# A change to a kernel

A Trainium2 kernel in Tile. Each change is traced through the code before it is run; then its result is given, and at the end why.

## The inputs

From the reference program:

~~~python
D_MODEL = 1024
BATCH = 1
SEQ = 1024
DEPTH = 2
CHUNK = 64
Q_BLOCK = 128
A_WIDTH = D_MODEL // 2
CONV_WIDTH = 31
B_WIDTH = D_MODEL // 2
LRU_BLOCKS = 8
LRU_BLOCK_DIM = B_WIDTH // LRU_BLOCKS
LRU_CONV_WIDTH = 4
LRU_C = 8.0
IN_WIDTH = 2 * A_WIDTH + 2 * B_WIDTH
DIFF_HEADS = D_MODEL // 128
DIFF_HEAD_DIM = 64
DIFF_V_DIM = 2 * DIFF_HEAD_DIM
QK_WIDTH = DIFF_HEADS * 2 * DIFF_HEAD_DIM
V_WIDTH = DIFF_HEADS * DIFF_V_DIM
ROPE_THETA = 10000.0
D_FF = ((8 * D_MODEL // 3 + 255) // 256) * 256
LN_EPS = 1e-5
DN_ALPHA = (2 * DEPTH) ** 0.25
DN_BETA = (8 * DEPTH) ** -0.25
N_EVEN = (DEPTH + 1) // 2
N_ODD = DEPTH // 2
NEG_INF = -1e30
kernel_name = 'hybrid_conv_lru_diffattn_streaming_encoder'
~~~

The reference program's inputs, by name, type and shape:

~~~text
x: float32 [1, 1024, 1024]
even_w_in: float32 [1, 1024, 2048]
even_b_in: float32 [1, 2048]
even_conv_w: float32 [1, 31, 512]
even_conv_b: float32 [1, 512]
even_cnorm_g: float32 [1, 512]
even_cnorm_b: float32 [1, 512]
even_lru_conv_w: float32 [1, 4, 512]
even_lru_conv_b: float32 [1, 512]
even_w_a: float32 [1, 8, 64, 64]
even_b_a: float32 [1, 512]
even_w_x: float32 [1, 8, 64, 64]
even_b_x: float32 [1, 512]
even_lru_lambda: float32 [1, 512]
even_w_out: float32 [1, 1024, 1024]
odd_w_qkv: float32 [1, 1024, 3072]
odd_lambda_q1: float32 [1, 64]
odd_lambda_k1: float32 [1, 64]
odd_lambda_q2: float32 [1, 64]
odd_lambda_k2: float32 [1, 64]
odd_subln_g: float32 [1, 128]
odd_w_out: float32 [1, 1024, 1024]
mix_ln_g: float32 [2, 1024]
mix_ln_b: float32 [2, 1024]
ffn_w_gate: float32 [2, 1024, 2816]
ffn_w_up: float32 [2, 1024, 2816]
ffn_w_down: float32 [2, 2816, 1024]
ffn_ln_g: float32 [2, 1024]
ffn_ln_b: float32 [2, 1024]
~~~

## The kernel

This version passes the check below. Parts that the changes do not touch are left out, as marked.

~~~python
import math
from collections import deque
import numpy as np
import concourse.bass as bass
import concourse.tile as tile
from concourse import mybir
F32 = mybir.dt.float32
F32R = mybir.dt.float32r
AF = mybir.ActivationFunctionType
ALU = mybir.AluOpType
AX = mybir.AxisListType
PSUM = bass.MemoryType.PSUM
DRAM = bass.MemoryType.DRAM
P = 128
S = 1024
D = 1024
KT = 8
HALF = 512
NPAGE = 35
MM = 215.7
PG = 1024
HALO = 32
NSMALL = 856
D_FF = 2816
NFF = D_FF // P
NCH = NFF // 2
EPS = 1e-5
ALPHA = 4 ** 0.25
LINIT = 0.8 - 0.6 * math.exp(-0.3)
NH = 8
class _Fake:
    def __getattr__(self, n):
        return self
    def __call__(self, *a, **k):
        return self
    def __getitem__(self, k):
        return self
    def __enter__(self):
        return self
    def __exit__(self, *a):
        return False
FAKE = _Fake()
class Page:
    def __init__(self, tile, r, kind, idx):
        self.tile, self.r, self.kind, self.idx = tile, r, kind, idx
class Bank:
    def __init__(self, i, ap):
        self.i, self.ap = i, ap
class Unit:
    def __init__(self, raw):
        self.raw, self.lo, self.hi = raw, None, None
SETS = {"Exp": ("exp",), "Tanh": ("exp", "sigmoid", "gelu", "silu"), "Sigmoid": ("sigmoid",), "Sqrt": ("sqrt",),
        "Gelu_apprx_tanh": ("gelu",), "Silu": ("silu",)}
class Order:
    ENGINES = ("pe", "act", "dve", "pool", "sp")
    def __init__(self, tc):
        self.tc = tc
        self.ops = []
        self.cells = {}
        self.users = {}
        self.tag_now = {}
        self.memo = {}
        self.before = {}
    def region(self, ap):
        key = (ap.offset, ap.ap, ap.name if ap.name.startswith(("SM", "PS")) else len(ap.tensor.shape) > 2)
        if ap.name.startswith("xt"):
            key += (1,)
        got = self.memo.get(key)
        if got is None:
            pat = ap.ap
            if ap.tensor.space == DRAM:
                g, pat, off, quads = 512, ap.ap, ap.offset, (0,)
            else:
# ... lines 74 to 80 left out
            starts = [off]
            run = 1
            for i, (st, n) in enumerate(pat):
                if i == len(pat) - 1 and st == 1:
                    run = n
                elif st:
                    starts = [s + st * j for s in starts for j in range(n)]
            cols = set()
            for s in starts:
                cols.update(range(s // g, (s + run - 1) // g + 1))
            if g == 512 and ap.tensor.space != DRAM:
                cols = range(min(cols), max(cols) + 1)
            got = self.memo[key] = tuple(c * 4 + q for c in cols for q in quads)
        return got
    def touch(self, i, deps, ap, write):
        name = ap.name
        if name.startswith(("in_", "out_")) or not hasattr(ap.tensor, "tag"):
            return
        tile = self.cells.get(name)
        if tile is None:
            tile = self.cells[name] = {}
            tag = ap.tensor.tag
            old = self.tag_now.get(tag)
            self.tag_now[tag] = name
            self.users[name] = set()
            if old:
                self.before[name] = old
        self.users[name].add(i)
        psum = name.startswith("PS")
        for c in self.region(ap):
            e = tile.get(c)
            if e is None:
                e = tile[c] = [None, []]
                for u in self.users.get(self.before.get(name), ()):
                    deps.setdefault(u, 0)
            if e[0] is not None and e[0] != i:
                if write:
                    deps.setdefault(e[0], 0)
                else:
                    deps[e[0]] = 1
            if write or psum:
                for r in e[1]:
                    if r != i:
                        deps.setdefault(r, 0)
                e[0], e[1] = i, []
            else:
                e[1].append(i)
    def note(self, eng, name, ins, a, k):
        i = len(self.ops)
        deps = {}
        aps = [x for x in (*a, *k.values()) if hasattr(x, "ap") and hasattr(x, "tensor")]
        out = a[0] if a else k["out"]
        outs = [out] + [k[x] for x in ("accum_out",) if x in k]
        reads = [x for x in aps if not any(x is o for o in outs)]
        for x in reads:
            self.touch(i, deps, x, False)
        for x in outs:
            self.touch(i, deps, x, True)
# ... lines 139 to 190 left out
    def lag(self, p, o, raw):
        if p.dma:
            return 1070 if o.eng == "pe" else 910
        if p.eng == o.eng:
            return (127 if p.eng == "dve" else 100 if p.eng in ("act", "pool") else 0) if raw else 0
        return {"pe": 197, "act": 140, "dve": 130, "pool": 75, "sp": 0}[p.eng] + (self.margin if o.eng == "pe" else 0)
    def solve(self):
# ... lines 198 to 219 left out
        free = dict.fromkeys(self.ENGINES, 0.0)
        ready = {e: [] for e in self.ENGINES}
        order = {e: [] for e in self.ENGINES}
# ... lines 223 to 231 left out
        while done < n:
# ... lines 233 to 274 left out
            for j, raw in succ[i]:
                est[j] = max(est[j], end + self.lag(o, ops[j], raw))
                left[j] -= 1
                if not left[j]:
                    ready[ops[j].eng].append(j)
                    dirty.add(ops[j].eng)
            done += 1
        self.total = max(free.values())
        return order
    margin = 70
    patience = 1500
    switch = 3000
    def apply(self):
        info = mybir.DependencyInfo(mybir.DependencyClass.NoSync, mybir.DependencyReason.DATA)
        for seq in self.solve().values():
            for a, b in zip(seq, seq[1:]):
                self.tc.add_manual_dep(self.ops[b].ins, self.ops[a].ins.name, info, reason="order")
        for name, old in self.before.items():
            a = self.ops[min(self.users[old], key=lambda i: self.start[i])]
            for i in self.users[name]:
                if not any(d in self.users[name] for d in self.ops[i].deps):
                    self.tc.add_manual_dep(self.ops[i].ins, a.ins.name, info, reason="page")
class Op:
    __slots__ = ("i", "ins", "eng", "deps", "cost", "table", "dma", "label")
    def __init__(self, i, ins, eng, deps):
        self.i, self.ins, self.eng, self.deps = i, ins, eng, deps
class Engine:
    def __init__(self, order, name, e):
        self.order, self.name, self.e = order, name, e
    def __getattr__(self, op):
        f = getattr(self.e, op)
        def call(*a, **k):
            r = f(*a, **k)
            self.order.note(self.name, op, r.ins, a, k)
            return r
        return call
class Core:
    def __init__(self, order, nc):
        for attr, name in (("tensor", "pe"), ("scalar", "act"), ("vector", "dve"), ("gpsimd", "pool"), ("sync", "sp")):
            setattr(self, attr, Engine(order, name, getattr(nc, attr)))
class Trunk:
    def __init__(self, tc, io, order=None, lead0=4, lead1=4, ratio1=1.75, ratio2=0.6, pool_a=9, pool_b=14):
        self.dry = order is None
        self.tc = FAKE if self.dry else tc
        self.rec = None if self.dry else Order(tc)
        self.nc = FAKE if self.dry else Core(self.rec, tc.nc)
        self.io = FAKE if self.dry else io
        self.lead0, self.lead1 = lead0, lead1
        self.ratio1, self.ratio2 = ratio1, ratio2
        self.pool_a, self.pool_b = pool_a, pool_b
        self.order = [] if self.dry else order
        self.next_use = 0
        self.next_load = 0
        self.loaded = {}
        self.live = 0
        self.cap = 4
        self.reserve = 0
        self.unsplit = 0
        self.ahead = 1
    def setup(self, sb, ps, dr):
        if self.dry:
            sb = ps = dr = FAKE
        self.sb = sb
        self.count = 0
        self.PS = ps.tile([P, 8, 512], F32, name="PS")
        self.qk_d = dr.tile([NH, 2, 2, P, S], F32, name="qk_d")
        self.v_d = dr.tile([2, S, D], F32, name="v_d")
        self.r_d = dr.tile([HALF, D], F32, name="r_d")
        self.SM = sb.tile([P, NSMALL], F32, name="SM")
        self.nsmall = 0
        self.rings = {}
        self.ident = self.small(P)
        self.nc.sync.dma_start(self.ident, self.io["eye"])
        self.free = deque(range(NPAGE))
        self.ring_h = {False: deque(), True: deque()}
        self.carved = {False: {}, True: {}}
        self.want = {False: 2, True: 3}
        self.xt = [sb.tile([P, KT * S], F32R, name=f"xt{i}") for i in range(2)]
        self.XTH, self.XTL = [x.rearrange("p (k t) -> p k t", k=KT) for x in self.xt]
        self.ring_x = deque()
        self.banks = deque(range(8))
    def small(self, n):
        self.nsmall += n
        assert self.nsmall <= NSMALL
        return self.SM[:, self.nsmall - n:self.nsmall]
    def ring(self, name, n, bufs):
        if name not in self.rings:
            self.rings[name] = [[self.small(n) for _ in range(bufs)], 0]
        r = self.rings[name]
        r[1] += 1
        return r[0][r[1] % bufs]
    def alloc(self, r=False, width=PG):
        assert self.free, "no page left"
        i = self.free.popleft()
        self.count += 1
        t = self.sb.tile([P, width], F32R if r else F32, tag=f"g{i}", name=f"g{i}_{self.count}")
        return Page(t, r, "g", i)
    def halloc(self, r=False):
        ring, carved = self.ring_h[r], self.carved[r]
        if not ring or (len(carved) < self.want[r] and len(self.free) > self.reserve):
            g = self.alloc(r)
            carved[g.idx] = [Page(g.tile[:, i * HALF:(i + 1) * HALF], r, "h", g.idx) for i in range(2)]
            ring.extend(carved[g.idx])
        return ring.popleft()
    def xalloc(self):
        return self.ring_x.popleft() if self.ring_x else self.halloc(True)
    def lend(self):
        for i in range(16):
            t = self.xt[i // 8][:, (i % 8) * S + HALF:(i % 8 + 1) * S]
            self.ring_x.append(Page(t, True, "x", i))
    def release(self, *pages):
        for p in pages:
            if p.kind == "g":
                self.free.append(p.idx)
            elif p.kind == "x":
                self.ring_x.append(p)
            else:
                ring, carved = self.ring_h[p.r], self.carved[p.r]
                ring.append(p)
                if len(carved) > self.want[p.r] and all(x in ring for x in carved[p.idx]):
                    for x in carved.pop(p.idx):
                        ring.remove(x)
                    self.free.append(p.idx)
    def pg(self, page):
        return page.tile.bitcast(F32) if page.r else page.tile
    def pr(self, page):
        assert page.r
        return page.tile
    def bank(self):
        i = self.banks.popleft()
        return Bank(i, self.PS[:, i, :])
    def unbank(self, *banks):
        for b in banks:
            self.banks.append(b.i)
    def unit_src(self, key):
        io = self.io
        kind = key[0]
        if kind == "win":
            return io["even_w_in"][0][:, key[1] * P:(key[1] + 1) * P], "col"
        if kind == "wout0":
            return io["even_w_out"][0][key[1] * P:(key[1] + 1) * P, :], "row"
        if kind == "gate":
            return io["ffn_w_gate"][key[1]][:, key[2] * P:(key[2] + 1) * P], "col"
        if kind == "up":
            return io["ffn_w_up"][key[1]][:, key[2] * P:(key[2] + 1) * P], "col"
        if kind == "down":
            return io["ffn_w_down"][key[1]][key[2] * P:(key[2] + 1) * P, :], "row"
        if kind == "qk":
            m, h = key[1], key[2]
            return io["odd_w_qkv"][0][:, m * D + h * P:m * D + (h + 1) * P], "col"
# ... lines 425 to 430 left out
    def load(self, key):
        nc = self.nc
        src, form = self.unit_src(key)
        u = Unit(self.alloc())
        raw = self.pg(u.raw)
        if form == "col":
            nc.sync.dma_start(raw.rearrange("p (k c) -> p k c", k=KT), src.rearrange("(k p) c -> p k c", p=P))
        elif form == "two":
            nc.sync.dma_start(raw.rearrange("p (k c) -> p k c", k=2), src.rearrange("(k p) c -> p k c", p=P))
        else:
            nc.sync.dma_start(raw, src)
        return u
    def ready(self, u):
        if u.hi is None:
            u.hi, u.lo = self.alloc(True), self.alloc(True)
            self.split(self.pr(u.hi), self.pr(u.lo), self.pg(u.raw))
            self.release(u.raw)
            self.unsplit -= 1
    def split(self, hi, lo, src):
        self.nc.scalar.copy(hi, src)
        self.nc.vector.tensor_tensor(lo, src, hi.bitcast(F32), ALU.subtract)
    def prefetch(self, n=9999):
        if self.dry:
            return
        while (self.next_load < min(n, len(self.order)) and self.live < self.cap
               and len(self.free) >= 3 + 2 * self.unsplit + self.reserve):
            self.fetch()
    def fetch(self):
        self.loaded[self.next_load] = self.load(self.order[self.next_load])
        self.next_load += 1
        self.live += 1
        self.unsplit += 1
    def get(self, *key):
        if self.dry:
            self.order.append(key)
            return FAKE
        i = self.next_use
        assert self.order[i] == key, (self.order[i], key)
        if i not in self.loaded:
            assert i == self.next_load
            self.fetch()
        self.next_use += 1
        u = self.loaded.pop(i)
        self.ready(u)
        self.prefetch()
        for n in range(i + 1, i + 1 + self.ahead):
            if n in self.loaded:
                self.ready(self.loaded[n])
        return u
    def drop(self, *units):
        if self.dry:
            return
        for u in units:
            self.release(u.lo, u.hi)
            self.live -= 1
        self.prefetch()
    def three(self, out, ah, al, bh, bl, start, stop):
        mm = self.nc.tensor.matmul
        mm(out, ah, bh, start=start, stop=False)
        mm(out, ah, bl, start=False, stop=False)
        mm(out, al, bh, start=False, stop=stop)
    def colmul(self, bank, u, h):
        self.run(self.colmul_g(bank, u, h))
    def colmul_g(self, bank, u, h):
        wh = self.pr(u.hi).rearrange("p (k c) -> p k c", k=KT)
        wl = self.pr(u.lo).rearrange("p (k c) -> p k c", k=KT)
        ts = slice(h * HALF, (h + 1) * HALF)
        for k in range(KT):
            self.three(bank.ap, wh[:, k, :], wl[:, k, :], self.XTH[:, k, ts], self.XTL[:, k, ts], k == 0, k == KT - 1)
            if k % 2:
                yield 6 * MM
    def run(self, g):
        for _ in g:
            pass
    def bcast(self, vec):
        p = self.alloc()
        self.nc.sync.dma_start(self.pg(p), vec.partition_broadcast(P))
        return p
    def layer_norm(self, r, g, b):
        nc = self.nc
        st = self.ring("st", 12, 4)
        mv = self.ring("mv", 4, 4)
        for i in range(2):
            nc.vector.bn_stats(st[:, 6 * i:6 * i + 6], r[:, i * 512:(i + 1) * 512])
        nc.vector.bn_aggr(mv[:, 0:2], st)
        nc.gpsimd.tensor_scalar(mv[:, 2:3], mv[:, 1:2], EPS, 1.0, ALU.add, ALU.mult)
        nc.gpsimd.tensor_tensor(mv[:, 3:4], mv[:, 2:3], self.mhalf, ALU.pow)
        nc.vector.scalar_tensor_tensor(r, r, mv[:, 0:1], self.pg(g), ALU.subtract, ALU.mult)
        nc.vector.scalar_tensor_tensor(r, r, mv[:, 3:4], self.pg(b), ALU.mult, ALU.add)
    def transpose_in(self, src, t):
        nc = self.nc
        for j in range(2):
            bk = self.bank()
            for i in range(4):
                k = 4 * j + i
                nc.tensor.transpose(bk.ap[:, i * P:(i + 1) * P], src[:, k * P:(k + 1) * P], self.ident)
            b3 = bk.ap.rearrange("p (k t) -> p k t", k=4)
            hi = self.XTH[:, 4 * j:4 * j + 4, t * P:(t + 1) * P]
            lo = self.XTL[:, 4 * j:4 * j + 4, t * P:(t + 1) * P]
            self.split(hi, lo, b3)
            self.unbank(bk)
    def constants(self):
        nc, io = self.nc, self.io
# ... lines 534 to 544 left out
        s1, s2 = self.pg(pa)[:, :P], self.pg(pb)[:, :P]
# ... lines 546 to 570 left out
    def vec(self, name, i=0):
        c = self.col[name] + i if not self.dry else 0
        return self.v1[:, c:c + 1]
    def mixer_constants(self):
        nc, io = self.nc, self.io
# ... lines 576 to 602 left out
        hi, lo = self.alloc(True), self.alloc(True)
# ... lines 604 to 606 left out
    def load_x(self, t, page):
        self.nc.sync.dma_start(self.pg(page), self.io["x"][0][t * P:(t + 1) * P, :])
    def glu(self, i, h, bv, bg):
        nc = self.nc
        s = self.halloc()
        nc.scalar.activation(self.pg(s), bg.ap, AF.Sigmoid, bias=self.vec("even_b_in", 4 + i))
        g = self.pg(self.Y[h][i])[:, HALO * h:HALO * h + HALF]
        nc.vector.scalar_tensor_tensor(g, bv.ap, self.vec("even_b_in", i), self.pg(s), ALU.add, ALU.mult)
        self.unbank(bv, bg)
        if h == 0:
            nc.vector.tensor_copy(self.pg(self.Y[1][i])[:, 0:HALO], g[:, HALF - HALO:HALF])
        self.release(s)
    def cv(self, h, i):
        w = HALF + HALO * h
        return self.pg(self.Y[h][i])[:, w:w + HALF]
    def xb(self, h, i):
        return self.pg(self.X[h][i])[:, 0:HALF]
    def ge(self, h, i):
        return self.pg(self.X[h][i])[:, HALF:]
# ... lines 626 to 630 left out
        def wcol(s):
            c = (30 - s) * 4 + i
            return self.v2[:, c:c + 1]
        def span(s):
            a = 0 if h else s
            return slice(a, HALF), g[:, off + a - s:off + HALF - s]
        pages = [self.cring[n % len(self.cring)] for n in range(self.cnext, self.cnext + 4)]
# ... lines 638 to 662 left out
    def conv_mean(self, h):
        nc = self.nc
        v = [self.cv(h, i) for i in range(4)]
        bm = self.bank()
        for i in range(4):
            nc.tensor.matmul(bm.ap, self.ones, v[i], start=i == 0, stop=i == 3)
        for i in range(4):
            nc.vector.tensor_sub(v[i], v[i], bm.ap)
        self.unbank(bm)
    def conv_var(self, h):
        nc = self.nc
        v = [self.cv(h, i) for i in range(4)]
        sq = [self.halloc() for _ in range(2)]
        self.bvar = self.bank()
        for i in range(4):
            q = self.pg(sq[i % 2])
            nc.scalar.activation(q, v[i], AF.Square)
            nc.tensor.matmul(self.bvar.ap, self.ones, q, start=i == 0, stop=i == 3)
        self.release(*sq)
    def conv_scale(self, h):
        nc = self.nc
        v = [self.cv(h, i) for i in range(4)]
        sd, rs = self.halloc(), self.halloc()
        nc.scalar.activation(self.pg(sd), self.bvar.ap, AF.Sqrt, bias=self.epsc)
        self.unbank(self.bvar)
        nc.vector.reciprocal(self.pg(rs), self.pg(sd))
        for i in range(4):
            nc.vector.tensor_mul(v[i], v[i], self.pg(rs))
            nc.scalar.activation(v[i], v[i], AF.Silu, bias=self.vec("even_cnorm_b", i), scale=self.vec("even_cnorm_g", i))
        self.release(sd, rs)
    def conv_out(self, h):
        ts = slice(h * HALF, (h + 1) * HALF)
        for i in range(4):
            self.split(self.XTH[:, i, ts], self.XTL[:, i, ts], self.cv(h, i))
# ... lines 697 to 699 left out
        hi, lo = self.bd
# ... lines 701 to 818 left out
        self.reserve = 0
# ... lines 820 to 843 left out
    def gate_in(self, i, h):
        u = self.get("win", 8 + i)
        bk = self.bank()
        self.colmul(bk, u, h)
        self.drop(u)
        self.nc.scalar.activation(self.ge(h, i), bk.ap, AF.Identity, bias=self.vec("even_b_in", 8 + i))
        self.unbank(bk)
    def conv_half_b(self):
        self.release(*self.cring)
        self.conv_mean(1)
        self.conv_var(1)
        self.conv_scale(1)
        self.conv_out(1)
        self.release(*self.Y[1])
    def rowmul(self, h, units, ks, first, done=None):
        nc = self.nc
        for t in range(4 * h, 4 * h + 4):
# ... lines 861 to 868 left out
            if done:
                done(t)
    def accumulate(self, t, cs, bk, first):
        nc = self.nc
        r = self.pg(self.r[t])[:, cs]
        if first:
            nc.vector.scalar_tensor_tensor(r, r, ALPHA, bk.ap, ALU.mult, ALU.add)
        else:
            nc.vector.tensor_add(r, r, bk.ap)
        self.unbank(bk)
    def layer0_out(self, h):
        for t in range(4 * h, 4 * h + 4):
            self.r[t] = self.alloc()
            self.load_x(t, self.r[t])
        parts = (0, 1) if h == 0 else (1, 0)
        for n, part in enumerate(parts):
            us = [self.get("wout0", 4 * part + i) for i in range(4)]
            def done(t):
                self.layer_norm(self.pg(self.r[t]), *self.gb)
            self.rowmul(h, us, range(4 * part, 4 * part + 4), n == 0, done if n else None)
            self.drop(*us)
    def turn(self, h):
        for t in range(4 * h, 4 * h + 4):
            self.transpose_in(self.pg(self.r[t]), t)
    def ff_up(self, h, us):
# ... lines 894 to 914 left out
        return out
    def ff_down(self, h, acts, units, first, done=None):
        n = len(acts)
        for t in range(4 * h, 4 * h + 4):
# ... lines 919 to 930 left out
        for hi, lo in acts:
            self.release(hi, lo)
    def ups(self, l, c, now=True):
        keys = [(kind, l, 2 * c + f) for f in range(2) for kind in ("gate", "up")]
        return [self.get(*k) if now else (lambda k=k: self.get(*k)) for k in keys]
    def downs(self, l, c):
        return [self.get("down", l, 2 * c + f) for f in range(2)]
    def ffn_lead(self, l, lead, hook=None):
        self.pend = None
        for c in range(lead):
            a = yield from self.ff_up(0, self.ups(l, c, False))
            if hook:
                hook(c)
            if self.pend:
                ds = self.downs(l, self.pend[0])
                yield from self.ff_down(0, self.pend[1], ds, self.pend[0] == 0)
                self.drop(*ds)
            self.pend = (c, a)
    def ffn(self, l, lead, turn_b, turn_a, done):
        run = self.run
# ... lines 951 to 981 left out
    def values(self, g, h):
        us = [self.get("v", g, u) for u in range(4)]
        for t in range(4 * h, 4 * h + 4):
            tok = slice(t * P, (t + 1) * P)
            bk = self.bank()
            for k in range(KT):
                wh = self.pr(us[k // 2].hi).rearrange("p (k c) -> p k c", k=2)[:, k % 2, :]
                wl = self.pr(us[k // 2].lo).rearrange("p (k c) -> p k c", k=2)[:, k % 2, :]
                self.three(bk.ap, self.XTH[:, k, tok], self.XTL[:, k, tok], wh, wl, k == 0, k == KT - 1)
                if k % 2:
                    yield 6 * MM
            hi, lo = self.halloc(True), self.halloc(True)
            self.split(self.pr(hi), self.pr(lo), bk.ap)
            self.unbank(bk)
            for i, x in enumerate((hi, lo)):
                self.nc.sync.dma_start(self.v_d[i, tok, g * 512:(g + 1) * 512], self.pg(x))
            self.release(hi, lo)
        self.drop(*us)
    def rope(self, h):
        nc = self.nc
        cos, sin = self.pg(self.cs[0]), self.pg(self.cs[1])
        for m in range(2):
            u = self.get("qk", m, h)
            x, rot = self.alloc(), self.alloc()
            xv, rv = self.pg(x), self.pg(rot)
            for hf in range(2):
                bk = self.bank()
                yield from self.colmul_g(bk, u, hf)
                nc.scalar.activation(xv[:, hf * HALF:(hf + 1) * HALF], bk.ap, AF.Identity, scale=1.0 if m else 0.125)
                self.unbank(bk)
            self.drop(u)
            for b in range(4):
                nc.sync.dma_start(rv[32 * b:32 * b + 32, :], xv[32 * (b ^ 1):32 * (b ^ 1) + 32, :])
            nc.gpsimd.tensor_tensor(rv, rv, sin, ALU.mult)
            nc.vector.tensor_mul(xv, xv, cos)
            nc.vector.tensor_add(xv, xv, rv)
            self.release(rot)
            for hf in range(2):
                cs = slice(hf * HALF, (hf + 1) * HALF)
                pages = self.halloc(True), self.halloc(True)
                self.split(self.pr(pages[0]), self.pr(pages[1]), xv[:, cs])
                if hf or m:
                    for i, p in enumerate(pages):
                        nc.sync.dma_start(self.qk_d[h, m, i][:, cs], self.pg(p))
                if hf:
                    self.release(*pages)
                else:
                    self.qk[h, m] = pages
            self.release(x)
    def load_qk(self, h):
        k = []
        for i in range(2):
            k.append([])
            for hf in range(2):
                p = self.xalloc()
                self.nc.sync.dma_start(self.pg(p), self.qk_d[h, 1, i][:, hf * HALF:(hf + 1) * HALF])
                k[i].append(p)
        q = []
        for i in range(2):
            p = self.xalloc()
            self.nc.sync.dma_start(self.pg(p), self.qk_d[h, 0, i][:, HALF:])
            q.append(p)
        return q, k
    def load_v(self, h, half):
        vs = []
        for i in range(2):
            vs.append([])
            for hf in range(half + 1):
                p = self.xalloc()
                self.nc.sync.dma_start(self.pg(p).rearrange("p (k c) -> p k c", k=4),
                                       self.v_d[i, hf * HALF:(hf + 1) * HALF, h * P:(h + 1) * P]
                                       .rearrange("(k p) c -> p k c", p=P))
                vs[i].append(p)
        return vs
    def scores(self, hd, pr, i):
        nc = self.nc
        qb = 2 * pr["j"] + i
        n = P * (qb + 1)
        if qb < 4:
            b = 2 * (qb % 2)
            sc = [self.PS[:, b + m, :] for m in range(2)]
            both = self.PS[:, b:b + 2, 0:n]
        else:
            sc = [self.PS[:, 2 * m:2 * m + 2, :].rearrange("p b c -> p (b c)") for m in range(2)]
            both = self.PS[:, 0:4, :].rearrange("p (m b) c -> p m (b c)", m=2)[:, :, 0:n]
        q = [self.pr(x) for x in hd["q"]]
        qs = slice(qb % 4 * P, (qb % 4 + 1) * P)
        for s0 in range(0, n, 512):
            s1 = min(s0 + 512, n)
            k = [self.pr(x[s0 // 512])[:, 0:s1 - s0] for x in hd["k"]]
            for a, b in ((0, 0), (0, 1), (1, 0)):
                for m in range(2):
                    ms = slice(64 * m, 64 * m + 64)
                    nc.tensor.matmul(sc[m][:, s0:s1], q[a][ms, qs], k[b][ms, :], start=a + b == 0, stop=a == 1)
        nc.vector.memset(both[0:64, :, n - 64:n], -1e30)
        w = self.ring("att", 8, 6)
        nb, ss = w[:, 0:2], w[:, 2:4]
        nc.vector.tensor_reduce(nb, both, AX.X, ALU.max, negate=True)
        alloc = self.halloc if n <= HALF else self.alloc
        p = [alloc(), alloc()]
        for m in range(2):
            nc.scalar.activation(self.pg(p[m])[:, 0:n], sc[m][:, 0:n], AF.Exp, bias=nb[:, m:m + 1],
                                 accum_out=ss[:, m:m + 1])
        nc.vector.reciprocal(w[:, 4:5], ss[:, 1:2])
        nc.vector.scalar_tensor_tensor(w[:, 5:6], ss[:, 0:1], self.neglam, w[:, 4:5], ALU.mult, ALU.mult)
        nc.vector.scalar_tensor_tensor(w[:, 6:7], ss[:, 0:1], EPS, ss[:, 0:1], ALU.mult, ALU.mult)
        p0, p1 = self.pg(p[0])[:, 0:n], self.pg(p[1])[:, 0:n]
        nc.vector.scalar_tensor_tensor(p0, p1, w[:, 5:6], p0, ALU.mult, ALU.add)
        self.release(p[1])
        pr["p"].append(p[0])
        pr["e"].append(w[:, 6:7])
        yield 6 * MM * n / 512
    def attn_turn(self, pr, b):
        j = pr["j"]
        bk = self.bank()
        blocks = [(0, 2 * b), (1, 2 * b), (0, 2 * b + 1), (1, 2 * b + 1)]
        if b == j:
            blocks.pop(2)
        for c, (i, kt) in enumerate(blocks):
            self.nc.tensor.transpose(bk.ap[:, c * P:(c + 1) * P], self.pg(pr["p"][i])[:, kt * P:(kt + 1) * P], self.ident)
        n = P * len(blocks)
        hi, lo = self.halloc(True), self.halloc(True)
        self.split(self.pr(hi)[:, 0:n], self.pr(lo)[:, 0:n], bk.ap[:, 0:n])
        self.unbank(bk)
        pr["a"][b] = (hi, lo)
        if b == j:
            self.release(*pr["p"])
        yield MM * n / 256
    def attn_v(self, pr, b):
        j = pr["j"]
        if b == 0:
            pr["o"] = self.bank()
        o = pr["o"].ap
        hi, lo = pr["a"].pop(b)
        vh, vl = [self.pr(x[b // 2]).rearrange("p (k c) -> p k c", k=4) for x in pr["hd"]["v"]]
        kt = 2 * b % 4
        self.three(o[:, 0:256], vh[:, kt, :], vl[:, kt, :], self.pr(hi)[:, 0:256], self.pr(lo)[:, 0:256], b == 0, False)
        kt += 1
        if b == j:
            self.three(o[:, 128:256], vh[:, kt, :], vl[:, kt, :], self.pr(hi)[:, 256:384], self.pr(lo)[:, 256:384],
                       False, True)
        else:
            self.three(o[:, 0:256], vh[:, kt, :], vl[:, kt, :], self.pr(hi)[:, 256:512], self.pr(lo)[:, 256:512],
                       False, False)
        self.release(hi, lo)
        if b == j:
            self.attn_gain(pr)
        yield 3 * MM
    def attn_gain(self, pr):
        nc = self.nc
        o = pr["o"].ap[:, 0:256]
        ob, sq = self.halloc(True), self.halloc()
        oh, ol = self.pr(ob)[:, 0:256], self.pr(ob)[:, 256:512]
        nc.scalar.activation(oh, o, AF.Identity, scale=self.gsub)
        nc.scalar.activation(self.pg(sq)[:, 0:256], o, AF.Square)
        nc.vector.scalar_tensor_tensor(ol, o, self.gsub, oh.bitcast(F32), ALU.mult, ALU.subtract)
        self.unbank(pr["o"])
        pr["ob"], pr["sq"] = ob, sq
    def attn_rms(self, pr):
# ... lines 1141 to 1143 left out
        for i in range(2):
            nc.tensor.matmul(bk.ap[:, 2 * i:2 * i + 2], self.pg(pr["sq"])[:, i * P:(i + 1) * P], self.one2, start=True, stop=True)
        for i in range(2):
            nc.vector.scalar_tensor_tensor(rs[:, i:i + 1], bk.ap[:, 2 * i:2 * i + 1], 1.0 / P, pr["e"][i], ALU.mult, ALU.add)
# ... lines 1148 to 1151 left out
        pr["rs"] = rs
        yield 100
    def attn_out(self, pr, i, dh):
        nc = self.nc
        hd = pr["hd"]
        if "u" not in hd:
            hd["u"] = self.get("wout1", hd["h"])
        u = hd["u"]
        t = 2 * pr["j"] + i
        cs = slice(dh * 512, (dh + 1) * 512)
        oh, ol = self.pr(pr["ob"])[:, i * P:(i + 1) * P], self.pr(pr["ob"])[:, 256 + i * P:256 + (i + 1) * P]
        bk = self.bank()
        self.three(bk.ap, oh, ol, self.pr(u.hi)[:, cs], self.pr(u.lo)[:, cs], True, True)
        r = self.pg(self.r[t])[:, cs]
        rs = pr["rs"][:, 2 + i:3 + i]
        if dh:
            s = self.halloc()
            nc.scalar.activation(self.pg(s), bk.ap, AF.Identity, scale=rs)
            nc.gpsimd.tensor_tensor(r, r, self.pg(s), ALU.add)
# ... lines 1171 to 1173 left out
        self.unbank(bk)
        if i == 1 and dh == 1:
            self.release(pr["ob"])
            if pr["j"] % 2:
                self.drop(u)
        yield 3 * MM
    def attention_constants(self):
        nc, io = self.nc, self.io
        t = self.halloc()
        lv = self.pg(t)
        for i, name in enumerate(("odd_lambda_q1", "odd_lambda_k1", "odd_lambda_q2", "odd_lambda_k2")):
            nc.sync.dma_start(lv[:, 64 * i:64 * i + 64], io[name][0].partition_broadcast(P))
        self.lam = self.small(4)
        for m in range(2):
            nc.vector.tensor_mul(lv[:, 256 + 64 * m:320 + 64 * m], lv[:, 128 * m:128 * m + 64], lv[:, 128 * m + 64:128 * m + 128])
            nc.vector.tensor_reduce(self.lam[:, m:m + 1], lv[:, 256 + 64 * m:320 + 64 * m], AX.X, ALU.add)
        nc.scalar.activation(self.lam[:, 0:2], self.lam[:, 0:2], AF.Exp)
        nc.vector.tensor_sub(self.lam[:, 2:3], self.lam[:, 1:2], self.lam[:, 0:1])
        self.neglam = self.lam[:, 3:4]
        nc.vector.tensor_scalar(self.neglam, self.lam[:, 2:3], -LINIT, 1.0, ALU.add, ALU.mult)
        self.release(t)
        self.gsub = self.small(1)
        nc.vector.tensor_scalar(self.gsub, self.vec("odd_subln_g"), 1.0 - LINIT, 0.0, ALU.mult, ALU.add)
    def attention(self):
        heads = list(range(NH))
        pairs = [(half, h, j) for half in range(2) for h in heads for j in (2 * half, 2 * half + 1)]
        first = pairs[0]
        hd = {"h": first[1], "half": 0, "v": self.load_v(first[1], 0)}
        nxt = None
        prev = prev2 = None
        def follow(i):
            if i + 1 < len(pairs) and pairs[i + 1][1] != pairs[i][1]:
                half, h, _ = pairs[i + 1]
                return half, h
            return None
        def steps(pr, pr2):
            out = []
            if pr2:
                out.append(self.attn_rms(pr2))
            seq = []
            if pr:
                j = pr["j"]
                ts = [self.attn_turn(pr, b) for b in range(j + 1)]
                vs = [self.attn_v(pr, b) for b in range(j + 1)]
                for b in range(j + 1):
                    seq.append(ts[b])
                    if b:
                        seq.append(vs[b - 1])
                seq.append(vs[j])
            ds = [self.attn_out(pr2, i, dh) for i in range(2) for dh in range(2)] if pr2 else []
            n = max(len(seq), 1)
            k = 0
            for a, x in enumerate(seq):
                out.append(x)
                while k < len(ds) and (k + 1) * n <= (a + 1) * len(ds):
                    out.append(ds[k])
                    k += 1
            out += ds[k:]
            return out
        for idx in range(len(pairs) + 2):
            cur = None
            fill = steps(prev, prev2)
            mid = len(fill) // 2
            if idx < len(pairs):
                half, h, j = pairs[idx]
                new = j % 2 == 0
                if new:
                    if nxt:
                        hd, nxt = nxt, None
                    if half == 0:
                        hd["q"], hd["k"] = self.qk.pop((h, 0)), [[x] for x in self.qk.pop((h, 1))]
                    nn = pairs[idx + 2] if idx + 2 < len(pairs) else None
                    if nn:
                        nxt = {"h": nn[1], "half": nn[0]}
                        if nn[0]:
                            nxt["q"], nxt["k"] = self.load_qk(nn[1])
                        if nn[0] == 0:
                            nxt["v"] = self.load_v(nn[1], nn[0])
                cur = {"hd": hd, "j": j, "p": [], "e": [], "a": {}}
                yield from self.scores(hd, cur, 0)
                for f in fill[:mid]:
                    yield from f
                yield from self.scores(hd, cur, 1)
                if not new:
                    self.release(*hd["q"], *[x for y in hd["k"] for x in y])
                for f in fill[mid:]:
                    yield from f
            else:
                for f in fill:
                    yield from f
            if prev and prev["j"] % 2:
                self.release(*[x for y in prev["hd"]["v"] for x in y])
                if hd is not prev["hd"] and "v" not in hd:
                    hd["v"] = self.load_v(hd["h"], 1)
            if prev2 and prev2["hd"]["h"] == heads[-1]:
                for i in range(2):
                    self.layer_norm(self.pg(self.r[2 * prev2["j"] + i]), *self.gb)
                if prev2["j"] == 1:
                    yield None
            prev, prev2 = cur, prev
    def layer1(self):
        nc, io = self.nc, self.io
        run = self.run
        self.cap = 5
        self.ahead = 2
        self.reserve = 2
        self.want = {False: 2, True: 3}
        self.cs = (self.alloc(), self.alloc())
        nc.sync.dma_start(self.pg(self.cs[0]), io["cos"])
        nc.sync.dma_start(self.pg(self.cs[1]), io["sin"])
        self.attention_constants()
        run(self.values(0, 0))
        self.turn(1)
        for t in range(4, 8):
            r = self.pg(self.r[t])
            nc.gpsimd.tensor_scalar(r, r, ALPHA, 0.0, ALU.mult, ALU.add)
            nc.sync.dma_start(self.r_d[(t - 4) * P:(t - 3) * P, :], r)
            self.release(self.r.pop(t))
        run(self.values(1, 0))
        self.qk = {}
        run(self.rope(0))
        run(self.rope(1))
        self.take_banks(4)
        self.want = {False: 4, True: 8}
        self.cap = 3
        self.gb = (self.bcast(io["mix_ln_g"][1]), self.bcast(io["mix_ln_b"][1]))
        att = self.attention()
        def rest():
            for h in range(2, NH):
                yield from self.rope(h)
            self.release(*self.cs)
            yield from self.values(0, 1)
            yield from self.values(1, 1)
        main = rest()
        self.mix(att, main, self.ratio1)
        run(main)
        self.lend()
        for t in range(4, 8):
            self.r[t] = self.alloc()
            nc.sync.dma_start(self.pg(self.r[t]), self.r_d[(t - 4) * P:(t - 3) * P, :])
        def lead():
            self.turn(0)
            yield 16 * 107
            yield from self.ffn_lead(1, self.lead1)
        main = lead()
        self.mix(att, main, self.ratio2)
        self.release(*self.gb)
        self.give_banks(4)
        run(main)
    def mix(self, side, main, ratio):
        debt = 0.0
        for c in side:
            if c is None:
                return
            debt += c * ratio
            while debt > 0:
                m = next(main, None)
                if m is None:
                    break
                debt -= m
    def take_banks(self, n):
        for i in range(n):
            self.banks.remove(i)
    def give_banks(self, n):
        self.banks.extend(range(n))
    def emit(self, stop=99):
        nc, io = self.nc, self.io
# ... lines 1341 to 1349 left out
        def lru_b(n):
            if n < 2:
                for i in range(2):
                    self.lru_gate(2 * n + i, 1)
            elif n == 2:
                self.release(*self.bd)
                self.lru_decay(1)
                self.lru_scan(1)
                self.release(*self.X[1])
        def done(t):
            self.layer_norm(self.pg(self.r[t]), *self.gb)
        def done_out(t):
            done(t)
            nc.sync.dma_start(io["out"][0][t * P:(t + 1) * P, :], self.pg(self.r[t]))
        def turn_a():
            self.turn(0)
            for t in range(4):
                r = self.pg(self.r[t])
                nc.gpsimd.tensor_scalar(r, r, ALPHA, 0.0, ALU.mult, ALU.add)
        self.cap = 8
        self.ahead = 4
# ... lines 1371 to 1385 left out
        self.ahead = 4
        self.run(self.ffn(1, self.lead1, lambda: self.turn(1), lambda: None, done_out))
_INS = ['x', 'even_w_in', 'even_b_in', 'even_conv_w', 'even_conv_b', 'even_cnorm_g', 'even_cnorm_b', 'even_lru_conv_w',
# ... lines 1389 to 1391 left out
def rope_tables():
    inv = (10000.0 ** (-np.arange(0, 64, 2, dtype=np.float64) / 64)).astype(np.float32)
    ang = (np.arange(S, dtype=np.float32)[None, :] * inv[:, None]).astype(np.float32)
    cos, sin = np.cos(ang).astype(np.float32), np.sin(ang).astype(np.float32)
    return np.concatenate([cos] * 4), np.concatenate([-sin, sin] * 2)
def trunk(tc, io, stop=99, dbg=None, **par):
    first = Trunk(None, None, **par)
    first.setup(None, None, None)
    first.emit(stop)
    with tc.tile_pool(name="sb", bufs=1) as sb, tc.tile_pool(name="ps", bufs=1, space=PSUM) as ps, \
            tc.tile_pool(name="dr", bufs=1, space=DRAM) as dr:
        k = Trunk(tc, io, first.order, **par)
        k.setup(sb, ps, dr)
        k.emit(stop)
        if dbg:
            dbg(k)
        k.rec.apply()
def kernel(**inputs):
# ... lines 1410 to 1412 left out
    arrays, io = {}, {}
# ... lines 1414 to 1418 left out
    for name, a in arrays.items():
        io[name] = nc.dram_tensor(f"in_{name}", a.shape, mybir.dt.from_np(a.dtype), kind="ExternalInput").ap()
    io["out"] = nc.dram_tensor("out_x", (1, S, D), F32, kind="ExternalOutput").ap()
# ... lines 1422 to 1426 left out
~~~

## The check

Each version is built for the chip and then run in the instruction-level simulator with its race detector on. The run must end, and the outputs must be finite and agree with the reference within bounds. A version can fail by a data race, a semaphore race, a deadlock, NaN or inf, wrong values, a read of memory that it has not written, or a refusal by the build. The simulator fills memory that was never written with NaN and refuses most reads of bytes that still belong to an earlier tile. Tile gives a tile its slot at its first write; tiles of one tag take their slots in the order in which the code first writes them, while other ready work may be reordered; a deadlock over slots is found when the kernel is built.

## Change 1, to the kernel above

~~~diff
--- before.py
+++ after.py
@@ -94,7 +94,7 @@
         return got
     def touch(self, i, deps, ap, write):
         name = ap.name
-        if name.startswith(("in_", "out_")) or not hasattr(ap.tensor, "tag"):
+        if not hasattr(ap.tensor, "tag"):
             return
         tile = self.cells.get(name)
         if tile is None:
@@ -337,7 +337,8 @@
         self.sb = sb
         self.count = 0
         self.PS = ps.tile([P, 8, 512], F32, name="PS")
-        self.qk_d = dr.tile([NH, 2, 2, P, S], F32, name="qk_d")
+        self.q_d = dr.tile([NH, 2, 2, 64, S], F32, name="q_d")
+        self.k_d = dr.tile([NH, 2, P, S], F32, name="k_d")
         self.v_d = dr.tile([2, S, D], F32, name="v_d")
         self.r_d = dr.tile([HALF, D], F32, name="r_d")
         self.SM = sb.tile([P, NSMALL], F32, name="SM")
@@ -376,11 +377,16 @@
             carved[g.idx] = [Page(g.tile[:, i * HALF:(i + 1) * HALF], r, "h", g.idx) for i in range(2)]
             ring.extend(carved[g.idx])
         return ring.popleft()
-    def xalloc(self):
-        return self.ring_x.popleft() if self.ring_x else self.halloc(True)
+    def pair(self):
+        return self.ring_x.popleft() if self.ring_x else self.alloc(True)
+    def two(self, p, r=False):
+        t = p.tile if p.kind == "x" else p.tile.rearrange("p (b t) -> p b t", b=2)
+        return t if r else t.bitcast(F32)
+    def part(self, p, b):
+        return self.pr(p) if p.kind == "h" else self.two(p, True)[:, b, :]
     def lend(self):
-        for i in range(16):
-            t = self.xt[i // 8][:, (i % 8) * S + HALF:(i % 8 + 1) * S]
+        for i in range(8):
+            t = (self.XTH, self.XTL)[i // 4][:, 2 * (i % 4):2 * (i % 4) + 2, HALF:]
             self.ring_x.append(Page(t, True, "x", i))
     def release(self, *pages):
         for p in pages:
@@ -474,7 +480,7 @@
         self.ready(u)
         self.prefetch()
         for n in range(i + 1, i + 1 + self.ahead):
-            if n in self.loaded:
+            if n in self.loaded and len(self.free) >= 2 + self.reserve:
                 self.ready(self.loaded[n])
         return u
     def drop(self, *units):
@@ -1018,40 +1024,44 @@
             self.release(rot)
             for hf in range(2):
                 cs = slice(hf * HALF, (hf + 1) * HALF)
-                pages = self.halloc(True), self.halloc(True)
-                self.split(self.pr(pages[0]), self.pr(pages[1]), xv[:, cs])
-                if hf or m:
-                    for i, p in enumerate(pages):
-                        nc.sync.dma_start(self.qk_d[h, m, i][:, cs], self.pg(p))
-                if hf:
-                    self.release(*pages)
-                else:
-                    self.qk[h, m] = pages
+                hi, lo = self.halloc(True), self.halloc(True)
+                self.split(self.pr(hi), self.pr(lo), xv[:, cs])
+                for i, p in enumerate((hi, lo)):
+                    if m:
+                        nc.sync.dma_start(self.k_d[h, i][:, cs], self.pg(p))
+                    else:
+                        for g in range(2):
+                            nc.sync.dma_start(self.q_d[h, g, g ^ i][:, cs], self.pg(p)[64 * g:64 * g + 64, :])
+                self.release(hi, lo)
             self.release(x)
-    def load_qk(self, h):
+    def load_qk(self, h, half):
+        nc = self.nc
+        q = self.pair()
+        nc.sync.dma_start(self.two(q), self.q_d[h][:, :, :, half * HALF:(half + 1) * HALF].rearrange("g i p t -> (i p) g t"))
         k = []
-        for i in range(2):
-            k.append([])
-            for hf in range(2):
-                p = self.xalloc()
-                self.nc.sync.dma_start(self.pg(p), self.qk_d[h, 1, i][:, hf * HALF:(hf + 1) * HALF])
-                k[i].append(p)
-        q = []
-        for i in range(2):
-            p = self.xalloc()
-            self.nc.sync.dma_start(self.pg(p), self.qk_d[h, 0, i][:, HALF:])
-            q.append(p)
-        return q, k
+        for hf in range(half + 1):
+            p = self.pair()
+            src = self.k_d[h, 0][:, hf * HALF:(hf + 1) * HALF].rearrange("(g p) t -> p g t", g=2)
+            for i in range(2):
+                nc.sync.dma_start(self.two(p)[64 * i:64 * i + 64], src)
+            k.append(p)
+        if half:
+            kl = self.pair()
+            nc.sync.dma_start(self.two(kl), self.k_d[h, 1].rearrange("p (b t) -> p b t", b=2))
+        else:
+            kl = self.halloc(True)
+            nc.sync.dma_start(self.pg(kl), self.k_d[h, 1][:, 0:HALF])
+        return {"q": q, "k": k, "kl": kl}
     def load_v(self, h, half):
         vs = []
         for i in range(2):
-            vs.append([])
+            p = self.pair() if half else self.halloc(True)
             for hf in range(half + 1):
-                p = self.xalloc()
-                self.nc.sync.dma_start(self.pg(p).rearrange("p (k c) -> p k c", k=4),
+                dst = self.two(p)[:, hf, :] if half else self.pg(p)
+                self.nc.sync.dma_start(dst.rearrange("p (k c) -> p k c", k=4),
                                        self.v_d[i, hf * HALF:(hf + 1) * HALF, h * P:(h + 1) * P]
                                        .rearrange("(k p) c -> p k c", p=P))
-                vs[i].append(p)
+            vs.append(p)
         return vs
     def scores(self, hd, pr, i):
         nc = self.nc
@@ -1064,15 +1074,17 @@
         else:
             sc = [self.PS[:, 2 * m:2 * m + 2, :].rearrange("p b c -> p (b c)") for m in range(2)]
             both = self.PS[:, 0:4, :].rearrange("p (m b) c -> p m (b c)", m=2)[:, :, 0:n]
-        q = [self.pr(x) for x in hd["q"]]
+        q = self.two(hd["q"], True)
         qs = slice(qb % 4 * P, (qb % 4 + 1) * P)
         for s0 in range(0, n, 512):
             s1 = min(s0 + 512, n)
-            k = [self.pr(x[s0 // 512])[:, 0:s1 - s0] for x in hd["k"]]
-            for a, b in ((0, 0), (0, 1), (1, 0)):
-                for m in range(2):
-                    ms = slice(64 * m, 64 * m + 64)
-                    nc.tensor.matmul(sc[m][:, s0:s1], q[a][ms, qs], k[b][ms, :], start=a + b == 0, stop=a == 1)
+            k = self.two(hd["k"][s0 // 512], True)[:, :, 0:s1 - s0]
+            kl = self.part(hd["kl"], s0 // 512)[:, 0:s1 - s0]
+            for m in range(2):
+                nc.tensor.matmul(sc[m][:, s0:s1], q[:, m, qs], k[:, m, :], start=True, stop=False)
+            for m in range(2):
+                ms = slice(64 * m, 64 * m + 64)
+                nc.tensor.matmul(sc[m][:, s0:s1], q[ms, m, qs], kl[ms, :], start=False, stop=True)
         nc.vector.memset(both[0:64, :, n - 64:n], -1e30)
         w = self.ring("att", 8, 6)
         nb, ss = w[:, 0:2], w[:, 2:4]
@@ -1090,7 +1102,7 @@
         self.release(p[1])
         pr["p"].append(p[0])
         pr["e"].append(w[:, 6:7])
-        yield 6 * MM * n / 512
+        yield 4 * MM * n / 512
     def attn_turn(self, pr, b):
         j = pr["j"]
         bk = self.bank()
@@ -1113,7 +1125,7 @@
             pr["o"] = self.bank()
         o = pr["o"].ap
         hi, lo = pr["a"].pop(b)
-        vh, vl = [self.pr(x[b // 2]).rearrange("p (k c) -> p k c", k=4) for x in pr["hd"]["v"]]
+        vh, vl = [self.part(x, b // 2).rearrange("p (k c) -> p k c", k=4) for x in pr["hd"]["v"]]
         kt = 2 * b % 4
         self.three(o[:, 0:256], vh[:, kt, :], vl[:, kt, :], self.pr(hi)[:, 0:256], self.pr(lo)[:, 0:256], b == 0, False)
         kt += 1
@@ -1198,14 +1210,9 @@
         heads = list(range(NH))
         pairs = [(half, h, j) for half in range(2) for h in heads for j in (2 * half, 2 * half + 1)]
         first = pairs[0]
-        hd = {"h": first[1], "half": 0, "v": self.load_v(first[1], 0)}
+        hd = {"h": first[1], "half": 0, "v": self.load_v(first[1], 0), **self.load_qk(first[1], 0)}
         nxt = None
         prev = prev2 = None
-        def follow(i):
-            if i + 1 < len(pairs) and pairs[i + 1][1] != pairs[i][1]:
-                half, h, _ = pairs[i + 1]
-                return half, h
-            return None
         def steps(pr, pr2):
             out = []
             if pr2:
@@ -1238,31 +1245,31 @@
                 half, h, j = pairs[idx]
                 new = j % 2 == 0
                 if new:
+                    if half and not pairs[idx - 1][0]:
+                        yield None
+                        nxt = {"h": h, "half": 1, **self.load_qk(h, 1)}
                     if nxt:
                         hd, nxt = nxt, None
-                    if half == 0:
-                        hd["q"], hd["k"] = self.qk.pop((h, 0)), [[x] for x in self.qk.pop((h, 1))]
-                    nn = pairs[idx + 2] if idx + 2 < len(pairs) else None
-                    if nn:
-                        nxt = {"h": nn[1], "half": nn[0]}
-                        if nn[0]:
-                            nxt["q"], nxt["k"] = self.load_qk(nn[1])
-                        if nn[0] == 0:
-                            nxt["v"] = self.load_v(nn[1], nn[0])
+                ahead = idx + (2 if half else 1)
+                if new == bool(half) and ahead < len(pairs) and pairs[ahead][0] == half:
+                    nn = pairs[ahead][1]
+                    nxt = {"h": nn, "half": half, **self.load_qk(nn, half)}
+                    if not half:
+                        nxt["v"] = self.load_v(nn, 0)
                 cur = {"hd": hd, "j": j, "p": [], "e": [], "a": {}}
                 yield from self.scores(hd, cur, 0)
                 for f in fill[:mid]:
                     yield from f
                 yield from self.scores(hd, cur, 1)
                 if not new:
-                    self.release(*hd["q"], *[x for y in hd["k"] for x in y])
+                    self.release(hd["q"], *hd["k"], hd["kl"])
                 for f in fill[mid:]:
                     yield from f
             else:
                 for f in fill:
                     yield from f
             if prev and prev["j"] % 2:
-                self.release(*[x for y in prev["hd"]["v"] for x in y])
+                self.release(*prev["hd"]["v"])
                 if hd is not prev["hd"] and "v" not in hd:
                     hd["v"] = self.load_v(hd["h"], 1)
             if prev2 and prev2["hd"]["h"] == heads[-1]:
@@ -1290,7 +1297,6 @@
             nc.sync.dma_start(self.r_d[(t - 4) * P:(t - 3) * P, :], r)
             self.release(self.r.pop(t))
         run(self.values(1, 0))
-        self.qk = {}
         run(self.rope(0))
         run(self.rope(1))
         self.take_banks(4)
@@ -1311,6 +1317,7 @@
         for t in range(4, 8):
             self.r[t] = self.alloc()
             nc.sync.dma_start(self.pg(self.r[t]), self.r_d[(t - 4) * P:(t - 3) * P, :])
+        self.mix(att, iter(()), 0)
         def lead():
             self.turn(0)
             yield 16 * 107
~~~

### Trace

1. The hunks in order.
 - `touch`: the name test for `in_`/`out_` goes; the `tag` test stays.
 - `setup`: `qk_d` becomes `q_d` [8,2,2,64,1024] and `k_d` [8,2,128,1024], both DRAM.
 - `pair`, `two`, `part` replace `xalloc`; `lend` gives 8 two-block pages instead of 16 halves.
 - `get`: the look-ahead `ready` gains a free-page test.
 - `rope`: all results go to DRAM; no pages are kept in `self.qk`.
 - `load_qk(h, half)`: one q page, one or two k pages, and `kl`. `load_v`: one page per hi/lo.
 - `scores`: 4 matmuls per 512 columns instead of 6; the yield is `4 * MM * n / 512`.
 - `attention`: loads at new places, one more `yield None`, releases by the new names.
 - `layer1`: `self.qk` goes; one extra `mix(att, iter(()), 0)`.

2. `touch`. Inputs and outputs are made by `nc.dram_tensor`, and tiles by pools. Whether a plain DRAM tensor carries a `tag` is not printed. If it lacks one, the return is the same as before. Nothing can be built on this.

3. Is the packed layout right? `rope` writes hi (i=0) of group g to `q_d[h, g, g]` and lo (i=1) to `q_d[h, g, g ^ 1]`. The load view `"g i p t -> (i p) g t"` has partition step 1024 and count 128, since i steps 64*1024 and p steps 1024. So block 0 holds hi0 on partitions 0-63 and lo0 on 64-127; block 1 holds lo1 on 0-63 and hi1 on 64-127.
 k block m holds khi_m in both partition halves, from the two DMAs to `[64 * i:64 * i + 64]`. The K=128 product is therefore qhi*khi + qlo*khi.
 The second matmul uses `q[ms, m, qs]`: m=0 gives hi0, m=1 gives hi1, against klo rows 64m. The same three terms as before come out.

4. PSUM flags. The Trainium skill, on PSUM, says a starting matmul clears the written-bits of the whole 2 KiB bank on its quadrants. For qb<4, m=0 and m=1 write banks b and b+1. For qb>=4, each m has two banks and each s0 one of them. Each bank gets one `start=True`, then one accumulating matmul, before its next start. No group clears another.

5. Operand legality. `two` on a g page is [128,2,512] with dim 0 stepping one row; on an x page it is `[:, 2i:2i+2, HALF:]` of `XTH` or `XTL`, the same shape with block step 1024. `q[:, m, qs]` is [128,128] and `k[:, m, :]` has at most 512 columns. The DMA to partitions 64-127 keeps the partition in dim 0. These shapes hold.

6. Pages in half 1. A head needs q 1, k 2, kl 1 and v 2. At idx 16 hd takes 4 x pages and nxt takes 4, so `ring_x` (8) is empty; `load_v(h, 1)` then takes 2 g pages. At idx 17 four x pages return; at idx 18 the next head takes them; v then releases 2 and takes 2. The extra need is 2 g pages, while half 0 no longer holds `self.qk` half pages. The full total depends on ff_up, ffn and other left-out lines, so `assert self.free` cannot be decided.

7. Generator hand-over. At idx 16 the new `yield None` ends the first `mix`; `run(main)` completes the ropes and `values(.,1)`; `lend` follows. Only then is `load_qk(h, 1)` emitted, so the xt halves are overwritten after their last reader in program order. The extra `mix` with ratio 0 runs idx 16 and 17, at whose ends `layer_norm` treats r[0..3], up to the old `yield None`. `turn(0)` starts afterwards. Half 1 therefore reads complete data.

8. Half 0 has no such `run(main)` between heads. Is each head's `rope` emitted before its load? The old code loaded nothing: `self.qk.pop((h, 0))` at idx 2h would have raised a KeyError. That guard is removed, so the pacing must be counted. The load condition is `new == bool(half)`: in half 0 it is true at odd idx, with `ahead = idx + 1`. So idx 1 loads head 1, idx 3 loads head 2, idx 5 loads head 3. Heads 0 and 1 have `run(self.rope(0))` and `run(self.rope(1))` first, which closes idx 0 and idx 1.

9. Head 2 at idx 3, in units of MM. A scores call yields qb+1.
 - idx 0: 1+2 = 3, no fill.
 - idx 1: 3+4 = 7, plus turn 1.5 and v 3 for prev j=0: 11.5.
 - idx 2: 3, plus prev j=1: turns 2+1.5, v 6; plus prev2: four `attn_out` of 3; plus `attn_rms` 100 ns: 24.5 and 100 ns.
 The sum is 39 MM + 100 ns. With `ratio1=1.75` the debt paid in is 68.25 MM + 175 ns, about 69.1 MM.
 `rope(2)` yields 6 MM sixteen times, 96 MM in all: m=0 hf=0, m=0 hf=1, then m=1 twice, 24 each. A debt of 69.1 lets twelve yields pass, 72 MM. The generator then stands at the last yield of m=1, hf=0.

10. What has been written then? After the eighth yield (48 MM) the code of m=0 ran, so `q_d[2]` is written. The `k_d[h, i][:, cs]` DMAs stand after both hf passes of m=1, beyond the sixteenth yield. At idx 3 `load_qk(2, 0)` issues `src = self.k_d[h, 0][:, 0:512]` and `self.k_d[h, 1][:, 0:HALF]` for h=2 with no earlier writer of those bytes. `touch` finds `e[0]` None, so no dependency leads from a write; the later write only waits for this read.

11. Does the default ratio fit the earlier kernel? There scores cost 1.5 times as much: idx 0-3 gave 4.5, 15, 26 and 27, or 72.5, times 1.75 = 126.9 MM before the pop at idx 4, against 96 needed. For head 7 it is 126.9 + 5*92.75 = 590.6 against 576. So 1.75 suits the old code narrowly, and no hunk changes it. `kernel` is partly left out and could pass another ratio; about 2.5 would be needed for idx 3.

12. Later heads worsen it. Before idx 5 the sum is 39+23.5+24.5 = 87, times 1.75 = 152 MM, against 192 for ropes 2 and 3. Head 3 is also loaded before its rope ends; at 152 even its `q_d[3]` halves need 96+48 = 144, just passed, while `k_d[3]` is missing.

13. The k tile of head 2 enters the scores at idx 4. The first fault met is the DMA read of `k_d[2]` bytes never written, on every schedule, since it is an emission-order fault. NaN in the scores is its consequence; a page shortage remains only possible. The forecast is failure by the unwritten read, with NaN as the nearest alternative name.

Verdict before the run: it reads memory that it has not written, or goes out of bounds (chance of passing: 8 in 100).

### Result

The version produced NaN or inf.

~~~text
NonfiniteError: k_d_65 has 65536 nan elements, 100%
~~~

## Trying a fix

Steps 8 to 10 found this: `load_qk(2, 0)` is emitted before `rope(2)` writes `k_d`. The 65536 NaN elements, 100%, are one 128 by 512 read of tile `k_d_65`. A repair must hold each load until its rope is emitted, whatever `ratio1` is.

~~~diff
--- before.py
+++ after.py
@@ -1035,4 +1035,5 @@
                 self.release(hi, lo)
             self.release(x)
+        self.roped = h
     def load_qk(self, h, half):
         nc = self.nc
@@ -1254,4 +1255,6 @@
                 if new == bool(half) and ahead < len(pairs) and pairs[ahead][0] == half:
                     nn = pairs[ahead][1]
+                    while self.roped < nn:
+                        yield MM
                     nxt = {"h": nn, "half": half, **self.load_qk(nn, half)}
                     if not half:
~~~

Each `yield MM` makes `mix` advance `rest` until `rope(nn)` has emitted all its stores, so both `q_d` and `k_d` gain a writer before the load; the dry pass takes the same steps. The loop ends because ropes run in head order. The risk is pages: at head 7 `values` may hold four units while the next head is loaded, likely within 35. The packed layout has not yet produced checked values. Chance of passing: 77 in 100.

The patched version passed the check.

The run confirms the emission-order fault; the patched version was not run on a chip. The patch cures it and gives up pacing by `ratio1` alone.

The message fits a `[64,2,512]` read too, so "one 128 by 512 read" is not shown. "whatever `ratio1` is" is no must: by the counts, step 11's 2.5 would also put these loads after their ropes, though it was not tried. "Each `yield MM`" may only pay back negative debt. "likely within 35" guessed at left-out lines.

## Why change 1 failed

The rule is that emission order fixes dependencies: a read emitted with no earlier write gets no edge from the later store, which can only wait for it. It comes from the code of `touch` and the result. Before the change, half 0 took its q and k pages from `self.qk`, which `rope` itself filled.

A chip would be harmed: the load takes whatever DRAM holds, not head 2's keys.

The trace in hindsight. The forecast was right about the fault; the checker reported it as NaN in the DRAM tile itself, which step 13 named only as the nearest alternative. Steps 8 to 10 decided it, and the counts of steps 9, 11 and 12 hold.

Step 8 is false in "The old code loaded nothing": in half 0 it called `load_v` for the next head; the q and k of half 0 were not loaded.

Step 12's second early load, head 3, is absent from the patched version through the `while`. Steps 2 and 6 rested on what is not printed (`tag`, page total); the patched version keeps both edits and passes. Step 11's doubt about another ratio in `kernel` is settled by the NaN result: no sufficient ratio was in force.

To carry over. When a change moves data from kept pages to a DRAM round trip, or alters the costs that pace two interleaved generators, count the writer's yields before each load; Tile cannot order a read after a write emitted later.
